# Hybrid transformer block with attention, linear recurrence and routed expert memory

A Trainium2 kernel in raw Bass, and a series of changes to it. Each change is traced through the code, then its result is given.

The kernel runs one block over 512 tokens: band and cross attention, a gated linear recurrence, a merge, and an expert layer that keeps 16 choices per head for each of 8 heads. Weights stream from HBM through ring slots, and the operands of large products are split into a high and a low float32r part before the matmuls. For the first 384 tokens the routes become dense tables: Vector builds one-hot rows in `ohA` and `ohB`, GpSimd multiplies `ohB` by the route weights, TensorE multiplies the two into PSUM banks, ScalarE copies the banks into `wt`, and the sync queue stores them to `table_dram`. The last 128 tokens gather their expert rows by indirect DMA instead. Counting semaphores such as `oh_a`, `oh_b`, `tab_mm` and `tab_copied` order the engines, with thresholds computed from the loop index.

## The inputs

The reference program's inputs, by name, type and shape:

~~~text
x: float32 [1, 512, 2048]
mem: float32 [1, 256, 2048]
norm1_g: float32 [2048]
w_in: float32 [2048, 4608]
attn_q_norm_g: float32 [128]
attn_k_norm_g: float32 [128]
rel_bias: float32 [8, 257]
conv_w: float32 [4, 512]
conv_b: float32 [512]
lru_wa: float32 [8, 64, 64]
lru_ba: float32 [512]
lru_wx: float32 [8, 64, 64]
lru_bx: float32 [512]
lru_lambda: float32 [512]
mem_norm_g: float32 [2048]
w_mem_kv: float32 [2048, 1024]
xq_norm_g: float32 [128]
xk_norm_g: float32 [128]
w_gate: float32 [2048, 6144]
b_gate: float32 [6144]
w_branch: float32 [2048, 2048]
w_o: float32 [2048, 2048]
norm2_g: float32 [2048]
w_peer_q: float32 [2048, 2048]
peer_keys: float32 [8, 2, 128, 128]
peer_u: float32 [16384, 2048]
peer_v: float32 [16384, 2048]
~~~

## The kernel

This version passes the check below. Parts that the changes do not touch are left out, as marked.

~~~python
from contextlib import ExitStack
import concourse.bass as bass
import numpy as np
from concourse import mybir
F32 = mybir.dt.float32
U32 = mybir.dt.uint32
F32R = mybir.dt.float32r
ALU = mybir.AluOpType
ACT = mybir.ActivationFunctionType
AX_X = mybir.AxisListType.X
P = 128
D = 2048
KC = D // P
S = 512
TT = S // P
MEM = 256
MT = MEM // P
CHUNK = 64
HA = 8
HC = 4
DH = 128
LC = 4
TAPS = 4
CLIP = 128
NREL = 2 * CLIP + 1
EXT = 3 * P
PH = 8
NKEYS = 128
TOPK = 16
JG = 8
NG = NKEYS // JG
ND = S - P
TG = TT - 1
TB = 32
NTB = ND // TB
HT = TB // 4
PAIRS = PH * TOPK
EPS = 1e-6
NEG = -1e30
LOWEST = -3.0e38
SCALE = float(DH) ** -0.5
SLOTS = 4
T_MK = 0
T_MV = T_MK + HC
T_LRU = T_MV + 4
T_QK = T_LRU + 2 * LC
N_QK = 2 * HA + HC
T_V = T_QK + N_QK
T_MIX = T_V + 8
T_WO = T_MIX + 4 * KC
T_PQ = T_WO + KC
S_QK = T_QK - T_LRU
S_V = T_V - T_LRU
S_MIX = T_MIX - T_LRU
S_WO = T_WO - T_LRU
T_EXP = T_PQ + 2 * PH
class Steps:
    def __init__(self, eng, sem):
        self.eng, self.sem, self.start, self.n, self.turn, self.per = eng, sem, 0, 0, None, 0
    def loop(self, turn, per, first=0):
        self.start, self.n, self.turn, self.per = self.start + self.n - first * per, 0, turn, per
    def end(self, turns):
        assert self.n == self.per, (self.n, self.per)
        self.start, self.n, self.turn = self.start + turns * self.per, 0, None
    def did(self, ins):
        ins.then_inc(self.sem, 1)
        self.n += 1
        return self.n
    def wait(self, n=None):
        n = self.start + (self.n if n is None else n)
        self.eng.wait_ge(self.sem, n if self.turn is None else self.turn * self.per + n)
def hybrid_block(nc, x_t, mem_t, g1, g2, gmem, head_g, w_memk, w_memv, w_qk, w_lru_in, w_v, rel_rev,
                 lru_w, lru_vec, w_mix, b_gate, w_o, w_pq, keys, w_exp, u_rows, v_rows, out_t):
    ctx = ExitStack()
    with ctx:
        def sb(name, shape, dt=F32):
            return ctx.enter_context(nc.sbuf_tensor(name, shape, dt))
        def sem(name):
            return ctx.enter_context(nc.semaphore(name))
        ones = sb("ones", [P, P])
        ident = sb("ident", [P, P])
        iota = sb("iota", [P, P])
        vecs = sb("vecs", [P, 3 * KC])
        hgain = sb("hgain", [P, 4])
# ... lines 85 to 93 left out
        QM, KV, QC, GL, XL = 0, 4096, 12288, 14336, 16384
        MK, MV, TZ, Z = 18448, 19472, 20496, 22544
        base = -(-nc.sbuf_base // 64) * 64
        def place(name, kib, dims, dt=F32):
            return nc.alloc_sbuf_tensor_at(name, [P, *dims], dt, offset=base + int(kib * 1024))
# ... lines 99 to 103 left out
        p_lo = place("p_lo", 88, [16, P], F32R)
        norm_hi = place("norm_hi", 0, [KC, S], F32R)
        norm_lo = place("norm_lo", 32, [KC, S], F32R)
        mix_hi = [place("mix_hi_a", 160, [12, S], F32R), place("mix_hi_b", 190.25, [4, S], F32R)]
        mix_lo = [place("mix_lo_a", 96, [HA, S], F32R), place("mix_lo_b", 152, [LC, S], F32R),
                  place("mix_lo_c", 144, [HC, S], F32R)]
        w_hi = [place(f"w_hi{i}", 80 + 16 * i, [16, P], F32R) for i in range(2)]
        w_lo = [place(f"w_lo{i}", 88 + 16 * i, [16, P], F32R) for i in range(2)]
        h_hi = place("h_hi", 32, [KC, S], F32R)
        h_lo = place("h_lo", 112, [KC, S], F32R)
        h_tok = place("h_tok", 32, [KC, S])[:, :, ND:]
        g_acc = place("g_acc", 112, [KC, S])[:, :, ND:]
        wt = [place(f"wt{i}", 80 + 16 * i, [NKEYS, TB]) for i in range(2)]
        ohA = [place(f"ohA{i}", 165 + 4 * i, [HT, P]) for i in range(2)]
        ohB = [place(f"ohB{i}", (156, 173, 177)[i], [HT, P]) for i in range(3)]
        gel_first = place("gel_first", 144, [JG, ND])
        act_hi = place("act_hi", 144, [JG, ND], F32R)
        act_lo = place("act_lo", 156, [JG, ND], F32R)
        wg = place("wg", 168, [NTB, JG, TB])
        gel = [place(f"gel{i}", 180 + 1.5 * i, [ND]) for i in range(2)]
        grow = [place(f"grow{i}", 183 + 8 * i, [D]) for i in range(2)]
        g_idx = place("g_idx", 200.5, [PAIRS], U32)
        g_w = place("g_w", 201, [PAIRS])
        g_dot = place("g_dot", 201.5, [PAIRS])
        g_act = place("g_act", 202, [PAIRS])
        g_col = [place(f"g_col{i}", 202.5 + i / 16, [1], U32) for i in range(2)]
        ident_r = place("ident_r", 203, [P], F32R)
        def at(offset, *dims):
            n = int(np.prod(dims))
            v = arena[:, offset:offset + n]
            if len(dims) == 1:
                return v
            names = "abcd"[:len(dims)]
            return v.rearrange(f"p ({' '.join(names)}) -> p {' '.join(names)}", **dict(zip(names[1:], dims[1:])))
        memT = at(QM, KC, MEM)
        xsq = at(KV, KC, S)
        msq = at(QC, KC, MEM)
        qT = at(QM, HA, S)
        kT = at(KV, HA, S)
        vA = at(KV + 4096, TT, HA * DH)
        qkc = at(QC, HC, S)
        gl = at(GL, LC, S)
        xl = at(XL, LC, S + TAPS - 1)
# ... lines 147 to 188 left out
        grec = at(MV + 64, TT * PH)
        routeT = at(XL, 3, ND)
        bank = [ctx.enter_context(nc.psum_tensor(f"bank{i}", [P, S], F32)) for i in range(8)]
        t_ps = [bank[4][:, :], bank[5][:, 0:3 * P], bank[6][:, 0:2 * P], bank[5][:, 3 * P:]]
        rel_dram = nc.dram_tensor("rel_ext", [P, HA, EXT], F32)
        table_dram = nc.dram_tensor("tables", [NTB, P, NKEYS * TB], F32).ap()
# ... lines 195 to 227 left out
                self.turned = sem(f"{n}_turned")
                self.probsT = sem(f"{n}_probsT")
                self.mixed = sem(f"{n}_mixed")
                self.out = sem(f"{n}_out")
        at_a, at_c = Attention("band"), Attention("cross")
        gate_ok, y_used, merged_ok = sem("gate_ok"), sem("y_used"), sem("merged_ok")
        x2_ok, x2_sq, x2_sum = sem("x2_ok"), sem("x2_sq"), sem("x2_sum")
        h2_ready = sem("h2_ready")
        h2_made, h2_hi = sem("h2_made"), sem("h2_hi")
        raw_in = [sem(f"raw_in{i}") for i in range(2)]
        split_hi, split_lo = sem("split_hi"), sem("split_lo")
        keys_in, pq_copied, pq_scores, sc_copied, sc_free = (
            sem("keys_in"), sem("pq_copied"), sem("pq_scores"), sem("sc_copied"), sem("sc_free"))
        g_shift, g_exp, route_ok, route_tr, route_copied = (
            sem("g_shift"), sem("g_exp"), sem("route_ok"), sem("route_tr"), sem("route_copied"))
        ident_ok, tok_mm, tok_copied = sem("ident_ok"), sem("tok_mm"), sem("tok_copied")
        acc_zero, gath_col, gath_free, gath_gelu, gath_act = (
            sem("acc_zero"), sem("gath_col"), sem("gath_free"), sem("gath_gelu"), sem("gath_act"))
        gath_in = [sem(f"gath_in{i}") for i in range(2)]
        tail_tr, tail_added = sem("tail_tr"), sem("tail_added")
        first_weighed, first_hi = sem("first_weighed"), sem("first_hi")
        oh_a, oh_j, oh_b = sem("oh_a"), sem("oh_j"), sem("oh_b")
        tab_mm, tab_copied = sem("tab_mm"), sem("tab_copied")
        tab_out = [sem(f"tab_out{i}") for i in range(2)]
        wg_in, u_gelu, act_part, act_ok, y_added = (
            sem("wg_in"), sem("u_gelu"), sem("act_part"), sem("act_ok"), sem("y_added"))
        out_done = sem("out_done")
        wait_held, pool_held = sem("wait_held"), sem("pool_held")
        dve_step, pool_step = sem("dve_step"), sem("pool_step")
        def band_s(e, q):
            return s_sb[e][:, s_at[q]:s_at[q + 1]]
        def cross_s(e, q):
            return s_sb[e][:, MEM * q:MEM * (q + 1)]
        def head_place(t, k):
            return arena[:, bass.ds((4 * t + k) * S + (t // 4) * (QC - 2 * HA * S), S)]
        def in_pairs(eng, heads, start, step):
            for e in range(2):
                start(e, e)
            with eng.Fori(0, heads // 2 - 1) as t:
                for e in range(2):
                    step(2 * t + e, e, True)
            for e in range(2):
                step(heads - 2 + e, e, False)
        def landed(eng, tile):
            eng.wait_ge(slot_in[tile % SLOTS], 16 * (tile // SLOTS + 1))
        block = ctx.enter_context(nc.Block())
        @block.sync
        def _(sync):
            def load(tile, src):
                if tile >= SLOTS:
                    sync.wait_ge(tile_done, tile - SLOTS + 1)
                slot = ring[tile % SLOTS][:, :, :].rearrange("p a b -> p (a b)")
                sync.dma_start(slot, src).then_inc(slot_in[tile % SLOTS], 16)
            def row(w, n):
                return w[bass.ds(n, 1)].rearrange("a p n -> p (a n)")
            for q in range(4):
                sync.dma_start(memT[:, 4 * q:4 * q + 4, :], mem_t[:, 4 * q:4 * q + 4, :]).then_inc(mem_in[q], 16)
# ... lines 285 to 291 left out
            def load_half(slot, src):
                sync.dma_start(ring[slot][:, :, :].rearrange("p a b -> p (a b)"), src).then_inc(pair_in[slot], 16)
            for k in range(2):
                sync.wait_ge(tile_done, T_MV + k + 1)
                load_half(k, w_lru_in[k])
            def load_pairs(w, split, first, turns):
                with sync.Fori(0, turns) as t:
                    for k in range(2):
                        sync.wait_ge(quarter_lo, 8 * t + 4 * (split + k + 1))
                        load_half(k, row(w, 2 * t + first + k))
            load_pairs(w_lru_in, 0, 2, LC - 1)
            load_pairs(w_qk, S_QK - 2, 0, N_QK // 2)
# ... lines 304 to 312 left out
            def load_raw(m, src):
                sync.wait_ge(split_lo, m - 1)
                sync.dma_start(ring[m_slot][:, :, :].rearrange("p a b -> p (a b)"), src).then_inc(raw_in[m_slot], 16)
# ... lines 316 to 321 left out
            for q in range(JG + 2):
                m_slot = q % 2
                load_raw(2 * PH + q, w_exp[q])
            with sync.Fori(0, NTB // 2) as t:
                for b in range(2):
                    sync.wait_ge(tab_copied, 16 * t + 8 * b + 8)
                    sync.dma_start(table_dram[bass.ds(2 * t + b, 1)].rearrange("a p n -> p (a n)"),
                                   wt[b][:, :, :].rearrange("p a b -> p (a b)")).then_inc(tab_out[b], 16)
            def load_tables(g):
                sync.dma_start(wg[:, :, :, :].rearrange("p a b c -> p a (b c)"),
                               table_dram[:, :, bass.ds(JG * TB * g, JG * TB)].rearrange("t p n -> p t n")
                               ).then_inc(wg_in, 16)
# ... lines 334 to 336 left out
            for b in range(2):
                sync.wait_ge(tab_out[b], 16 * (NTB // 2))
            with sync.Fori(1, NG) as g:
                sync.wait_ge(act_ok, JG * g)
# ... lines 341 to 350 left out
            sync.wait_ge(out_done, 16 * 8)
        @block.gpsimd
        def _(pool):
            nc.gpsimd.memset(ident[:, :], 0.0).then_inc(pool_step, 1)
            pool.iota(iota[:, :], [[1, P]], base=0, channel_multiplier=0,
                      allow_small_or_imprecise_dtypes=True).then_inc(const_made, 1)
            pool.wait_ge(pool_step, 1)
            pool.affine_select(out=ident[:, :], in_=ident[:, :], compare_op=ALU.not_equal, fill=1.0, base=0,
                               pattern=[[-1, P]], channel_multiplier=1).then_inc(const_made, 1)
            nc.gpsimd.memset(xl[:, :, 0:TAPS - 1], 0.0).then_inc(xl_zero, 1)
            nc.gpsimd.memset(lw, 0.0).then_inc(lw_zero, 1)
            def low_part(slot, number):
                for q in range(4):
                    part = slice(4 * q, 4 * q + 4)
                    pool.wait_ge(quarter_hi, 4 * number + q + 1)
                    nc.gpsimd.tensor_tensor(p_lo[:, part, :], ring[slot][:, part, :], p_hi[:, part, :].bitcast(F32),
                                            ALU.subtract).then_inc(quarter_lo, 1)
            with pool.Fori(0, S_MIX // 2) as t:
# ... lines 369 to 374 left out
            def stage(a, heads, q_of, v_of, v_tiles):
                def q_stage(h, e):
                    nc.gpsimd.tensor_copy(qs[e], q_of[:, bass.ds(h, 1), :].rearrange("p a s -> p (a s)")).then_inc(a.staged_q, 1)
                def v_stage(h, e):
                    nc.gpsimd.tensor_copy(vs[e][:, 0:v_tiles, :], v_of[:, :, bass.ds(h * DH, DH)]).then_inc(a.staged_v, 1)
                for e in range(2):
                    q_stage(e, e)
# ... lines 382 to 394 left out
            pool.wait_ge(merged_ok, KC)
            nc.gpsimd.memset(sumsq, 0.0).then_inc(x2_sum, 1)
            def add_square(c):
                pool.wait_ge(x2_ok, c + 1)
                pool.wait_ge(x2_sum, c + 1)
                xk = xT[:, bass.ds(c, 1), :].rearrange("p a s -> p (a s)")
                nc.gpsimd.tensor_tensor(sqx, xk, xk, ALU.mult).then_inc(x2_sq, 1)
                pool.wait_ge(x2_sq, c + 1)
                nc.gpsimd.tensor_tensor(sumsq, sumsq, sqx, ALU.add).then_inc(x2_sum, 1)
            with pool.Fori(0, KC // 2 - 1) as t:
                for k in range(2):
# ... lines 406 to 409 left out
                add_square(c)
            with pool.Fori(0, PH + JG // 2) as t:
                for b in range(2):
                    pool.wait_ge(split_hi, 2 * t + b + 1)
                    nc.gpsimd.tensor_tensor(w_lo[b][:, :, :], ring[b][:, :, :], w_hi[b][:, :, :].bitcast(F32),
                                            ALU.subtract).then_inc(split_lo, 1)
            def gather(number, rows, t):
                for b in range(2):
                    pool.wait_ge(gath_free, 2 * t + b + 1 + number * PAIRS)
                    nc.gpsimd.tensor_copy(g_col[b][:, :], g_idx[:, bass.ds(2 * t + b, 1)]).then_inc(gath_col, 1)
                    pool.wait_ge(gath_col, 2 * t + b + 1 + number * PAIRS)
                    pool.sem_inc(pool_held, 1)
                    pool.indirect_dma_start(grow[b][:, :], None, rows, bass.IndirectOffsetOnAxis(g_col[b][:, :], 0)
                                            ).then_inc(gath_in[b], 16)
            gather(0, u_rows, 0)
            def weigh_first(t, b):
                pool.wait_ge(tab_copied, 8 * t + 8)
                part = gel_first[:, :, bass.ds(TB * t, TB)]
                nc.gpsimd.tensor_tensor(part, part, wt[b][:, 0:JG, :], ALU.mult).then_inc(first_weighed, 1)
            pool.wait_ge(route_copied, 3)
            pool.wait_ge(u_gelu, JG)
            with pool.Fori(0, NTB // 6) as u:
                for i in range(6):
                    for q in range(4):
                        rows = ohB[(4 * i + q) % 3][:, :, :]
                        pool.wait_ge(oh_j, 24 * u + 4 * i + q + 1)
                        weights = routeT[:, 2, bass.ds(6 * TB * u + TB * i + HT * q, HT)]
                        nc.gpsimd.tensor_tensor(rows, rows, weights.unsqueeze(2).to_broadcast([P, HT, P]), ALU.mult
                                                ).then_inc(oh_b, 1)
                        if i and q == 1:
                            weigh_first(6 * u + i - 1, (i - 1) % 2)
                weigh_first(6 * u + 5, 1)
            with pool.Fori(1, PAIRS // 2) as t:
                gather(0, u_rows, t)
            with pool.Fori(0, PAIRS // 2) as t:
                gather(1, v_rows, t)
        @block.scalar
        def _(act_e):
            def f(out, in_, func=ACT.Copy, **kw):
                return nc.scalar.activation(out, in_, func, **kw)
            for dst, src in ((vecs[:, 0:KC], g1), (vecs[:, KC:2 * KC], g2), (vecs[:, 2 * KC:], gmem),
                             (hgain[:, :], head_g), (bgate[:, :], b_gate), (lvec[:, :, :], lru_vec)):
                act_e.dma_start(dst, src).then_inc(vec_in, 16)
            act_e.dma_start(rext[:, P - 1:], rel_rev).then_inc(rel_in, 16)
            act_e.wait_ge(lw_zero, 1)
            for side in range(2):
                for half in range(2):
                    sl = slice(64 * half, 64 * half + 64)
                    act_e.dma_start(lw[sl, side, :, sl], lru_w[side, half]).then_inc(lw_in, 16)
            for q in range(4):
                act_e.wait_ge(mem_in[q], 16)
                f(msq[:, 4 * q:4 * q + 4, :], memT[:, 4 * q:4 * q + 4, :], ACT.Square).then_inc(mem_sq, 1)
            act_e.wait_ge(const_made, 4)
# ... lines 463 to 467 left out
            def head_root(n, width, number):
                act_e.wait_ge(head_ss, number)
                f(rt[n % 2][:, 0:width], bank[4 + n % 2][:, 0:width], ACT.Sqrt, scale=1.0 / DH,
                  bias=eps[:, 0:1]).then_inc(head_rt, 1)
# ... lines 472 to 491 left out
            def high_part(slot, number, tiles, used, quarters=range(4)):
                act_e.wait_ge(pair_in[slot], 16 * tiles)
                for q in quarters:
                    if q < 3:
                        act_e.wait_ge(part_used, 3 * number + q - 2)
                    else:
                        act_e.wait_ge(tile_done, used)
                    part = slice(4 * q, 4 * q + 4)
                    f(p_hi[:, part, :], ring[slot][:, part, :]).then_inc(quarter_hi, 1)
# ... lines 501 to 509 left out
            act_e.dma_start(rel_dram.ap().rearrange("p h n -> h p n"),
                            rext[:, :].unsqueeze(1).to_broadcast([HA, P, EXT])).then_inc(rel_out, 16)
            def two_ahead(n, quarters=range(4)):
                high_part(n % 2, n + 2 - T_LRU, (n - T_LRU) // 2 + 2, n + 2, quarters)
            def gates(side, dst):
                for k in range(LC):
                    act_e.wait_ge(lru_mm, LC * side + k + 1)
                    f(dst[:, k, :], bank[4 + k][:, :], ACT.Sigmoid, bias=lvec[:, 5 + side, k:k + 1]).then_inc(lru_sig, 1)
# ... lines 518 to 536 left out
            act_e.wait_ge(h_ready, KC)
            def heads(t, first):
                for k in range(4):
                    act_e.wait_ge(tile_done, 4 * t + T_QK + k + 1)
# ... lines 541 to 555 left out
            act_e.wait_ge(rel_out, 16)
            act_e.dma_start(tb, bass.AP(rel_dram, P - 1, [[HA * EXT - 1, P], [EXT, HA], [1, 2 * P]])).then_inc(bias_in, 16)
            for half in range(2):
                for n in range(3):
# ... lines 560 to 566 left out
                def exps(h, e):
                    for q in range(TT):
                        act_e.wait_ge(a.shifted, TT * h + q + 1)
                        f(s_of(e, q), exp_in(e, q), ACT.Exp, bias=nmax[:, e, q:q + 1], scale=scale,
                          accum_out=ssum[:, e, q:q + 1]).then_inc(a.exped, 1)
                def copies(h, e, more):
                    act_e.wait_ge(a.mixed, h)
                    for kt in range(tiles):
                        act_e.wait_ge(a.turned, tiles * h + (tiles if kt else 1))
                        f(dst[kt], turned_ps[kt]).then_inc(a.probsT, 1)
                    if more:
                        exps(h + 2, e)
# ... lines 579 to 581 left out
            def next_tile(c, b, quarters=range(4)):
                high_part((b + 1) % 2, 4 * c + S_MIX + b + 1, 2 * c + (S_MIX + b + 1) // 2 + 1, 4 * c + T_MIX + b + 1,
                          quarters)
            def chunk_gates(c):
                for b in range(3):
                    next_tile(c, b)
                    act_e.wait_ge(tile_done, 4 * c + T_MIX + b + 1)
                    if b == 0:
                        act_e.wait_ge(merged_ok, c)
                    f(sig[:, b, :], bank[b][:, :], ACT.Sigmoid, bias=bgate[:, bass.ds(KC * b + c, 1)]
                      ).then_inc(gate_ok, 1)
            def merged_high(c):
                act_e.wait_ge(merged_ok, c + 1)
                f(h_hi[:, c, :], merged[:, c, :]).then_inc(m_hi_ok, 1)
# ... lines 596 to 610 left out
            act_e.dma_start(kys, keys).then_inc(keys_in, 16)
            def high(n, b, free):
                act_e.wait_ge(raw_in[b], 16 * (n // 2) + 16)
                if free:
                    act_e.wait_ge(tile_done, n + T_PQ - 1)
                f(w_hi[b][:, :, :], ring[b][:, :, :]).then_inc(split_hi, 1)
# ... lines 617 to 635 left out
            def high_in_turn(t, k):
                b = k % 2
                act_e.wait_ge(raw_in[b], 32 * t + 16 * (k // 2 + 1) + 16)
                act_e.wait_ge(tile_done, 4 * t + T_PQ + k + 1)
                f(w_hi[b][:, :, :], ring[b][:, :, :]).then_inc(split_hi, 1)
# ... lines 641 to 653 left out
            for k in range(3):
                act_e.wait_ge(route_tr, k + 1)
                f(routeT[:, k, :], bank[4 + k][:, 0:ND]).then_inc(route_copied, 1)
            with act_e.Fori(0, NTB // 2) as t:
                for b in range(2):
# ... lines 659 to 661 left out
                    for q in range(8):
                        act_e.wait_ge(tab_mm, 16 * t + 8 * b + q + 1)
                        f(wt[b][:, :, 4 * q:4 * q + 4].rearrange("p j t -> p t j"),
                          bank[q][:, :].rearrange("p (t j) -> p t j", t=4)).then_inc(tab_copied, 1)
                act_e.wait_ge(first_weighed, 2 * t + 1)
            act_e.wait_ge(tab_out[0], 16 * (NTB // 2))
            act_e.wait_ge(first_weighed, NTB - 1)
            high(2 * PH + JG, 0, True)
            act_e.wait_ge(first_weighed, NTB)
            for j in range(JG):
                f(act_lo[:, j, :], gel_first[:, j, :]).then_inc(first_hi, 1)
            act_e.wait_ge(tab_out[1], 16 * (NTB // 2))
            high(2 * PH + JG + 1, 1, True)
            def experts(g, last, steps=range(16)):
# ... lines 676 to 692 left out
        def _(dve):
# ... lines 694 to 704 left out
            dve.wait_ge(rel_in, 16)
            v.tensor_copy(rext[:, 0:P - 1], rext[:, P - 1:P].to_broadcast([HA, P - 1])).then_inc(rel_filled, 1)
            lam = lvec[:, 7, :]
            v.scalar_tensor_tensor(out=sp[:, 0, :], in0=lam, scalar=-1.0, in1=lam, op0=ALU.mult, op1=ALU.max).then_inc(lam_abs, 1)
            def head_norm(n, dst, width, gain, number):
                dve.wait_ge(head_rt, number)
                r = rt[n % 2][:, 0:width]
                st.did(v.reciprocal(r, r))
                st.wait()
                v.scalar_tensor_tensor(out=dst, in0=dst, scalar=gain, in1=r, op0=ALU.mult, op1=ALU.mult
                                       ).then_inc(head_ok, 1)
# ... lines 716 to 730 left out
            def step(ins):
                st.did(ins)
                st.wait()
# ... lines 734 to 831 left out
            def cross_scores(h, e):
                for q in range(TT):
                    dve.wait_ge(at_c.scores, TT * h + q + 1)
                    st.did(v.reduce_max(smax[:, e, q:q + 1], bank[q][:, 0:MEM], AX_X))
                    st.wait()
                    v.tensor_scalar(nmax[:, e, q:q + 1], smax[:, e, q:q + 1], -SCALE, None, ALU.mult).then_inc(at_c.shifted, 1)
# ... lines 838 to 855 left out
            def merged_low(c):
                dve.wait_ge(m_hi_ok, c + 1)
                v.tensor_tensor(h_lo[:, c, :], merged[:, c, :], h_hi[:, c, :].bitcast(F32), ALU.subtract
                                ).then_inc(m_ready, 1)
# ... lines 860 to 889 left out
                def pause():
                    st.wait()
                    dve.sem_inc(wait_held, 1)
# ... lines 893 to 904 left out
            with dve.Fori(0, PH // 2) as t:
                st.loop(t, 2 * (15 * TT + 12))
                for e in range(2):
                    for side in range(2):
# ... lines 909 to 911 left out
                        dve.sem_inc(sc_free, 1)
                    step(v.tensor_tensor(cand, sv[:, e, 0, :, :].unsqueeze(3).to_broadcast([P, TT, TOPK, TOPK]),
                                         sv[:, e, 1, :, :].unsqueeze(2).to_broadcast([P, TT, TOPK, TOPK]), ALU.add))
                    best16([(cand[:, m, :, :].rearrange("p a b -> p (a b)"), fv[:, m, :], fpos[:, m, :]) for m in range(TT)])
                    pos = fpos.rearrange("p a b -> p (a b)")
                    st.did(v.tensor_scalar(fa, pos, 4, None, ALU.logical_shift_right))
                    step(v.tensor_scalar(fb, pos, TOPK - 1, None, ALU.bitwise_and))
                    for side, which in ((0, fa), (1, fb)):
                        st.did(v.tensor_tensor(pick[:, side, :, :], which.unsqueeze(2).to_broadcast([P, TT * TOPK, TOPK]),
                                               iota[:, 0:TOPK].unsqueeze(1).to_broadcast([P, TT * TOPK, TOPK]), ALU.is_equal))
                    st.wait()
                    for side in range(2):
                        pk = pick[:, side, :, :].rearrange("p (m k) n -> p m k n", m=TT)
                        st.did(v.tensor_tensor(pk, pk, si[:, e, side, :, :].unsqueeze(2).to_broadcast([P, TT, TOPK, TOPK]), ALU.mult))
                    st.wait()
                    for side, dst in ((0, ires), (1, jres)):
                        st.did(v.reduce_sum(dst.rearrange("p m k -> p (m k)"), pick[:, side, :, :], AX_X))
                    st.wait()
                    for which, src in ((0, ires), (1, jres), (2, fv)):
                        dst = route[:, which, :, bass.ds(2 * t + e, 1), :].rearrange("p m a k -> p m (a k)")
                        st.did(v.tensor_scalar(dst, src, 0.0, None, ALU.add))
                    st.wait()
                st.end(PH // 2)
            gv = route[:, 2, :, :, :].rearrange("p m h k -> p (m h) k")
            step(v.reduce_max(gmx, gv, AX_X))
            v.tensor_tensor(gv, gv, gmx.unsqueeze(2).to_broadcast([P, TT * PH, TOPK]), ALU.subtract).then_inc(g_shift, 1)
            dve.wait_ge(g_exp, 1)
            step(v.reduce_sum(gsum, gv, AX_X))
            step(v.reciprocal(grec, gsum))
            v.tensor_tensor(gv, gv, grec.unsqueeze(2).to_broadcast([P, TT * PH, TOPK]), ALU.mult).then_inc(route_ok, 1)
            gi, gj, gw = (route[:, w, TG, :, :].rearrange("p h k -> p (h k)") for w in range(3))
            step(v.scalar_tensor_tensor(out=g_idx[:, :], in0=gi, scalar=float(NKEYS), in1=gj, op0=ALU.mult, op1=ALU.add))
            step(v.tensor_copy(g_w[:, :], gw))
            dve.wait_ge(route_tr, 3)
            dve.sem_inc(gath_free, 2)
            dve.wait_ge(tok_mm, 1)
            v.memset(g_acc, 0.0).then_inc(acc_zero, 1)
            dve.wait_ge(route_copied, 3)
            def one_hots(t, first):
                for k in range(12):
                    token = 3 * TB * t + HT * k
                    for which, made, rows, free in ((1, oh_j, ohB[k % 3], 3), (0, oh_a, ohA[k % 2], 2)):
                        if not first or k >= free:
                            dve.wait_ge(tab_mm, 24 * t + 2 * (k - free) + 2)
                        v.tensor_tensor(rows[:, :, :], iota[:, :].unsqueeze(1).to_broadcast([P, HT, P]),
                                        routeT[:, which, bass.ds(token, HT)].unsqueeze(2).to_broadcast([P, HT, P]),
                                        ALU.is_equal).then_inc(made, 1)
            one_hots(0, True)
            with dve.Fori(1, NTB // 3) as t:
                one_hots(t, False)
            def low(b, number):
                dve.wait_ge(split_hi, number)
                v.tensor_tensor(w_lo[b][:, :, :], ring[b][:, :, :], w_hi[b][:, :, :].bitcast(F32), ALU.subtract
                                ).then_inc(split_lo, 1)
            low(0, 2 * PH + JG + 1)
            for j in range(JG):
                dve.wait_ge(first_hi, j + 1)
                v.tensor_tensor(act_hi[:, j, :], gel_first[:, j, :], act_lo[:, j, :].bitcast(F32), ALU.subtract
                                ).then_inc(act_ok, 1)
            low(1, 2 * PH + JG + 2)
            dve.wait_ge(tok_copied, 4)
            def dot(g, q):
                dve.wait_ge(gath_in[q % 2], 128 * g + 16 * (q // 2) + 16)
                row = grow[q % 2][:, :].rearrange("p (a n) -> p a n", a=KC)
                v.scalar_tensor_tensor(out=row, in0=row, scalar=1.0, in1=h_tok, op0=ALU.mult, op1=ALU.mult,
                                       accum_out=g_dot[:, bass.ds(16 * g + q, 1)]).then_inc(gath_free, 1)
            def gather_add(g, q):
                dve.wait_ge(gath_in[q % 2], 128 * g + 16 * (q // 2) + 16)
                dve.wait_ge(gath_free, 16 * g + q + 2)
                row = grow[q % 2][:, :].rearrange("p (a n) -> p a n", a=KC)
                v.scalar_tensor_tensor(out=g_acc, in0=row, scalar=g_act[:, bass.ds(16 * g + q - PAIRS, 1)], in1=g_acc,
                                       op0=ALU.mult, op1=ALU.add).then_inc(gath_free, 1)
            def weigh(g, q):
                prod = gel[q % 2][:, :]
                v.tensor_tensor(prod.rearrange("p (a b) -> p a b", a=NTB), prod.rearrange("p (a b) -> p a b", a=NTB),
                                wg[:, :, q, :], ALU.mult).then_inc(act_part, 1)
                dve.wait_ge(act_part, 2 * JG * (g - 1) + 2 * q + 1)
                v.tensor_copy(act_hi[:, q, :], prod).then_inc(act_part, 1)
                dve.wait_ge(act_part, 2 * JG * (g - 1) + 2 * q + 2)
                v.tensor_tensor(act_lo[:, q, :], prod, act_hi[:, q, :].bitcast(F32), ALU.subtract).then_inc(act_ok, 1)
            def add_outputs(g, q):
                dve.wait_ge(tile_done, 16 * g + T_EXP + q + 1)
                for c in (2 * (q - JG), 2 * (q - JG) + 1):
                    v.tensor_tensor(xT[:, c, 0:ND], xT[:, c, 0:ND], bank[4 + c % 4][:, 0:ND], ALU.add).then_inc(y_added, 1)
            def experts(g, last, gathered):
                dve.wait_ge(wg_in, 16 * g)
                for q in range(16):
# ... lines 999 to 1001 left out
                    else:
                        add_outputs(g, q)
                    if not (last and q >= 14):
                        low(q % 2, 16 * g + q + 2 * PH + 3)
                    gathered(g, q)
# ... lines 1007 to 1020 left out
            for b in range(4):
                dve.wait_ge(tail_tr, b + 1)
                v.tensor_tensor(xT[:, 4 * b:4 * b + 4, ND:], xT[:, 4 * b:4 * b + 4, ND:],
                                bank[b][:, :].rearrange("p (a n) -> p a n", a=4), ALU.add).then_inc(tail_added, 1)
        @block.tensor
        def _(pe):
            def mm(out, lhsT, rhs, start=True, stop=True):
                return nc.tensor.matmul(out, lhsT, rhs, start=start, stop=stop)
            def project(n, out, rhs):
                landed(pe, n)
                for k in range(KC):
                    ins = mm(out, ring[n % SLOTS][:, k, :], rhs(k), start=(k == 0), stop=(k == KC - 1))
                ins.then_inc(tile_done, 1)
            def head_sum(n, width, number):
                pe.wait_ge(head_sq, number)
                mm(bank[4 + n % 2][:, 0:width], ones[:, :], sq[n % 2][:, 0:width]).then_inc(head_ss, 1)
# ... lines 1037 to 1069 left out
            def split_mm(out, wh, wl, rh, rl, start, stop):
                mm(out, wh, rh, start=start, stop=False)
                mm(out, wh, rl, start=False, stop=False)
                return mm(out, wl, rh, start=False, stop=stop)
            def project_split(number, out, r_hi, r_lo, between=None):
                for q in range(4):
                    pe.wait_ge(quarter_lo, 4 * number + q + 1)
                    for c in range(4 * q, 4 * q + 4):
                        ins = split_mm(out, p_hi[:, c, :], p_lo[:, c, :], r_hi[:, c, :], r_lo[:, c, :], c == 0, c == KC - 1)
                    ins.then_inc(part_used if q < 3 else tile_done, 1)
                    if q == 0 and between is not None:
                        between()
# ... lines 1082 to 1084 left out
            def lru_gates(side):
                pe.wait_ge(lw_in, 64)
                pe.wait_ge(conv_ok, LC)
                for k in range(LC):
                    if side:
                        pe.wait_ge(lru_sig, k + 1)
                    mm(bank[4 + k][:, :], lw[:, side, k, :], xc[:, k, :]).then_inc(lru_mm, 1)
# ... lines 1092 to 1095 left out
            def last_head(t, k):
                pe.wait_ge(head_rt, 4 * t + k + HC - 2)
                head_sum((k - 1) % 4, S, 4 * t + k + HC)
            def heads(t, first):
                for k in range(4):
                    if first:
# ... lines 1102 to 1127 left out
            def band_scores(h, e):
                pe.wait_ge(at_a.staged_q, h + 1)
                pe.wait_ge(at_a.taken, TT * h)
                for q in range(TT):
                    mm(bank[q][:, 0:(q + 1) * P], qs[e][:, q * P:(q + 1) * P],
                       kT[:, bass.ds(h, 1), 0:(q + 1) * P].rearrange("p a s -> p (a s)")).then_inc(at_a.scores, 1)
            def cross_scores(h, e):
                pe.wait_ge(at_c.staged_q, h + 1)
                pe.wait_ge(at_c.exped, TT * h)
                for q in range(TT):
                    mm(bank[q][:, 0:MEM], qs[e][:, q * P:(q + 1) * P],
                       mk[:, bass.ds(h, 1), :].rearrange("p a s -> p (a s)")).then_inc(at_c.scores, 1)
            def attention(a, heads, scores, turn, tiles, mix):
                def step(h, e, more):
# ... lines 1142 to 1154 left out
            def band_turn(e, q):
                for kt in range(q + 1):
                    ins = nc.tensor.transpose(t_ps[kt][:, (q - kt) * P:(q - kt + 1) * P],
                                              band_s(e, q)[:, kt * P:(kt + 1) * P], ident[:, :])
                    if q == TT - 1:
                        ins.then_inc(at_a.turned, 1)
            def cross_turn(e, q):
                for kt in range(MT):
                    ins = nc.tensor.transpose(bank[4 + kt][:, q * P:(q + 1) * P], cross_s(e, q)[:, kt * P:(kt + 1) * P],
                                              ident[:, :])
                    if q == TT - 1:
                        ins.then_inc(at_c.turned, 1)
# ... lines 1167 to 1172 left out
            with pe.Fori(0, KC) as c:
# ... lines 1174 to 1177 left out
                pe.wait_ge(branch_ready, KC)
                first = (0, HA, HA + LC, KC)
                for n in range(KC):
                    if n % 4 == 0:
                        pe.wait_ge(quarter_lo, 16 * c + 4 * (S_MIX + 3) + n // 4 + 1)
                    b = 2 if n >= first[2] else int(n >= first[1])
                    ins = split_mm(bank[3 + b][:, :], p_hi[:, n, :], p_lo[:, n, :], branch_hi[n], branch_lo[n],
                                   n == first[b], n + 1 == first[b + 1])
                    if n % 4 == 3:
                        ins.then_inc(part_used if n < KC - 1 else tile_done, 1)
# ... lines 1188 to 1195 left out
            def scores(n, k):
                pe.wait_ge(pq_copied, n + 1)
                for m in range(TT):
                    ins = mm(bank[4 + k][:, m * P:(m + 1) * P], qp[:, k, m * P:(m + 1) * P],
                             kys[:, bass.ds(n, 1), :].rearrange("p a n -> p (a n)"))
                ins.then_inc(pq_scores, 1)
            def queries(t, first):
                for k in range(4):
                    b = k % 2
                    pe.wait_ge(split_lo, 4 * t + k + 1)
                    for c in range(KC):
                        pe.wait_ge(h2_ready, c + 1)
                        ins = split_mm(bank[k][:, :], w_hi[b][:, c, :], w_lo[b][:, c, :], h_hi[:, c, :], h_lo[:, c, :],
                                       c == 0, c == KC - 1)
                        if c == KC // 2 - 1 and not (first and k == 0):
                            if not first:
                                pe.wait_ge(sc_copied, 4 * t + k - 4)
                            scores(4 * t + k - 1, (k - 1) % 4)
# ... lines 1214 to 1225 left out
            def u_products(g):
                for j in range(JG):
                    b = j % 2
                    pe.wait_ge(split_lo, 16 * g + 2 * PH + j + 1)
                    pe.wait_ge(u_gelu, JG * g + max(j - 3, 0))
                    for c in range(KC):
                        ins = split_mm(bank[j % 4][:, 0:ND], w_hi[b][:, c, :], w_lo[b][:, c, :],
                                       h_hi[:, c, 0:ND], h_lo[:, c, 0:ND], c == 0, c == KC - 1)
                    ins.then_inc(tile_done, 1)
            pe.wait_ge(tok_copied, 4)
            u_products(0)
            pe.wait_ge(route_ok, 1)
            pe.wait_ge(sc_copied, 2 * PH)
            for w in range(3):
                for m in range(TG):
                    ins = nc.tensor.transpose(bank[4 + w][:, m * P:(m + 1) * P],
                                              route[:, w, m, :, :].rearrange("p h k -> p (h k)"), ident[:, :])
                ins.then_inc(route_tr, 1)
            pe.wait_ge(route_copied, 3)
            pe.wait_ge(u_gelu, JG)
            def tables(t, first):
                for k in range(12):
                    pe.wait_ge(oh_a, 12 * t + k + 1)
                    pe.wait_ge(oh_b, 12 * t + k + 1)
                    for b in (2 * k, 2 * k + 1):
                        if not first or b >= 8:
                            pe.wait_ge(tab_copied, 24 * t + b - 7)
                        for n in range(4):
                            row = 4 * (b % 2) + n
                            ins = mm(bank[b % 8][:, n * P:(n + 1) * P], ohA[k % 2][:, row, :], ohB[k % 3][:, row, :])
                        ins.then_inc(tab_mm, 1)
            tables(0, True)
            with pe.Fori(1, NTB // 3) as t:
                tables(t, False)
            pe.wait_ge(tab_copied, 8 * NTB)
            def v_products(g, a_hi, a_lo):
                for c in range(KC):
                    b = (c // 2) % 2
                    if c % 2 == 0:
                        pe.wait_ge(split_lo, 16 * g + 2 * PH + JG + c // 2 + 1)
                    pe.wait_ge(y_added, KC * g + max(c - 3, 0))
                    for j in range(JG):
                        if c == 0:
                            pe.wait_ge(act_ok, JG * g + j + 1)
                        part = JG * (c % 2) + j
# ... lines 1271 to 1283 left out
def stationary(w):
    k, n = w.shape
    return np.ascontiguousarray(w.reshape(k // P, P, n // P, P).transpose(2, 1, 0, 3)).reshape(n // P, P, -1)
def moving(w):
    k, n = w.shape
    v = w.reshape(4, 4, P, n // 512, 512).transpose(3, 0, 2, 1, 4)
    return np.ascontiguousarray(v).reshape(-1, P, 2048)
def by_partition(vec):
    return np.ascontiguousarray(vec.reshape(-1, P).T)
# ... lines 1293 to 1318 left out
def kernel(**inputs):
# ... lines 1320 to 1323 left out
    args = [nc.dram_tensor(n, v.shape, mybir.dt.from_np(v.dtype), kind="ExternalInput").ap() for n, v in arrays.items()]
    out_t = nc.dram_tensor("out_t", (P, KC, S), F32, kind="ExternalOutput").ap()
# ... lines 1326 to 1330 left out
~~~

## The check

Each version is built for the chip and then run in the instruction-level simulator with its race detector on. The run must end, and the outputs must be finite and agree with the reference within bounds. A version can fail by a data race (a PSUM bank conflict among them), a semaphore race, a deadlock, NaN or inf, wrong values, a read of memory that it has not written, or a refusal by the build. The simulator fills memory that was never written with NaN and refuses most reads of bytes that still belong to an earlier tile.

## Change 1, to the kernel above

~~~diff
--- before.py
+++ after.py
@@ -122,6 +122,7 @@
         wg = place("wg", 168, [NTB, JG, TB])
         gel = [place(f"gel{i}", 180 + 1.5 * i, [ND]) for i in range(2)]
         grow = [place(f"grow{i}", 183 + 8 * i, [D]) for i in range(2)]
+        rst = [place(f"rst{i}", 199 + 0.375 * i, [3, TB]) for i in range(2)]
         g_idx = place("g_idx", 200.5, [PAIRS], U32)
         g_w = place("g_w", 201, [PAIRS])
         g_dot = place("g_dot", 201.5, [PAIRS])
@@ -246,7 +247,7 @@
         gath_in = [sem(f"gath_in{i}") for i in range(2)]
         tail_tr, tail_added = sem("tail_tr"), sem("tail_added")
         first_weighed, first_hi = sem("first_weighed"), sem("first_hi")
-        oh_a, oh_j, oh_b = sem("oh_a"), sem("oh_j"), sem("oh_b")
+        oh_i, oh_a, oh_b = sem("oh_i"), sem("oh_a"), sem("oh_b")
         tab_mm, tab_copied = sem("tab_mm"), sem("tab_copied")
         tab_out = [sem(f"tab_out{i}") for i in range(2)]
         wg_in, u_gelu, act_part, act_ok, y_added = (
@@ -428,17 +429,9 @@
                 nc.gpsimd.tensor_tensor(part, part, wt[b][:, 0:JG, :], ALU.mult).then_inc(first_weighed, 1)
             pool.wait_ge(route_copied, 3)
             pool.wait_ge(u_gelu, JG)
-            with pool.Fori(0, NTB // 6) as u:
-                for i in range(6):
-                    for q in range(4):
-                        rows = ohB[(4 * i + q) % 3][:, :, :]
-                        pool.wait_ge(oh_j, 24 * u + 4 * i + q + 1)
-                        weights = routeT[:, 2, bass.ds(6 * TB * u + TB * i + HT * q, HT)]
-                        nc.gpsimd.tensor_tensor(rows, rows, weights.unsqueeze(2).to_broadcast([P, HT, P]), ALU.mult
-                                                ).then_inc(oh_b, 1)
-                        if i and q == 1:
-                            weigh_first(6 * u + i - 1, (i - 1) % 2)
-                weigh_first(6 * u + 5, 1)
+            with pool.Fori(0, NTB // 2) as u:
+                for i in range(2):
+                    weigh_first(2 * u + i, i)
             with pool.Fori(1, PAIRS // 2) as t:
                 gather(0, u_rows, t)
             with pool.Fori(0, PAIRS // 2) as t:
@@ -949,13 +942,22 @@
             dve.wait_ge(route_copied, 3)
             def one_hots(t, first):
                 for k in range(12):
-                    token = 3 * TB * t + HT * k
-                    for which, made, rows, free in ((1, oh_j, ohB[k % 3], 3), (0, oh_a, ohA[k % 2], 2)):
-                        if not first or k >= free:
-                            dve.wait_ge(tab_mm, 24 * t + 2 * (k - free) + 2)
-                        v.tensor_tensor(rows[:, :, :], iota[:, :].unsqueeze(1).to_broadcast([P, HT, P]),
-                                        routeT[:, which, bass.ds(token, HT)].unsqueeze(2).to_broadcast([P, HT, P]),
-                                        ALU.is_equal).then_inc(made, 1)
+                    block, q = k // 4, k % 4
+                    if q == 0:
+                        v.tensor_copy(rst[block % 2][:, :, :], routeT[:, :, bass.ds(3 * TB * t + TB * block, TB)]
+                                      ).then_inc(oh_i, 1)
+                    if not first or k >= 2:
+                        dve.wait_ge(tab_mm, 24 * t + 2 * (k - 2) + 2)
+                    if q == 0:
+                        dve.wait_ge(oh_i, 3 * t + block + 1)
+                    rows = rst[block % 2]
+                    v.tensor_tensor(ohA[k % 2][:, :, :], iota[:, :].unsqueeze(1).to_broadcast([P, HT, P]),
+                                    rows[:, 0, HT * q:HT * q + HT].unsqueeze(2).to_broadcast([P, HT, P]),
+                                    ALU.is_equal).then_inc(oh_a, 1)
+                    for i in range(HT):
+                        c = HT * q + i
+                        v.tensor_scalar(ohB[k % 3][:, i, :], iota[:, :], rows[:, 1, c:c + 1], rows[:, 2, c:c + 1],
+                                        ALU.is_equal, ALU.mult).then_inc(oh_b, 1)
             one_hots(0, True)
             with dve.Fori(1, NTB // 3) as t:
                 one_hots(t, False)
@@ -1246,7 +1248,7 @@
             def tables(t, first):
                 for k in range(12):
                     pe.wait_ge(oh_a, 12 * t + k + 1)
-                    pe.wait_ge(oh_b, 12 * t + k + 1)
+                    pe.wait_ge(oh_b, 12 * HT * t + HT * k + HT)
                     for b in (2 * k, 2 * k + 1):
                         if not first or b >= 8:
                             pe.wait_ge(tab_copied, 24 * t + b - 7)
~~~

The change moves the weighting of `ohB` from the GpSimd queue into the Vector engine's `one_hots`, which reads each block's routes from a copy in one of two `rst` buffers. Two things are to be checked: whether each copy into `rst[block % 2]` is ordered after every read of that buffer's previous block, and whether the `oh_b` count awaited in `tables` covers all writes to `ohB[k % 3]`.

`rst[block % 2]` gives blocks 0, 1 and 2 of a trip the buffers 0, 1 and 0, so block 2 of one trip and block 0 of the next share `rst[0]`. Block 2 is k = 8 to 11, and each of those steps reads `rst[0]` in one `ohA` build and eight `tensor_scalar` builds. At t = 1 the copy into `rst[0]` stands above the `tab_mm` wait of its own step. The last wait before it is that of k = 11 at t = 0, for 2 * 9 + 2 = 20. `tables` adds two per step, so 20 covers steps 0 to 9, and step 9 awaited `oh_a` 10 and `oh_b` 80, which reach Vector's work only through k = 9.

`oh_b` rises by eight per step, and `12 * HT * t + HT * k + HT` counts all eight rows, so that place holds.

No semaphore covers the reads of k = 10 and 11. The Trainium skill's VectorE page calls the flush between ops no data-visibility fence. The copy therefore overwrites `rst[0]` unordered against the `ohA[0]` build of k = 10, the first such read.

Verdict: it fails with a data race.

Result: the version failed with a data race.

~~~text
RaceCondition: Single-core race (core 0)
WRITE(rst0_88) without proper synchronization with prior op READ(rst0_88) which is DVE instruction #1296, but this WRITE is only synchronized with DVE instructions through #1295.
Prior Instruction I-4216 : DVE TensorTensor wait:S[tab_mm]>=18 out=[dt.float32@ohA0_75_set:[[1024, 128], [1, 1024]]] in=[dt.float32@iota_set:[[128, 128], [0, 8], [1, 128]], dt.float32@rst0_88_set+16:[[96, 128], [1, 8], [0, 128]]] op=AluOpType.is_equal  update:S[oh_a]++1
Current Instruction I-4240 : DVE TensorCopy out=[dt.float32@rst0_88_set:[[96, 128], [1, 96]]] in=[dt.float32@arena_55_set:R[DVE_tmp_4247][[26640, 128], [384, 3], [1, 32]]]  update:S[oh_i]++1
~~~

## Change 2, to the kernel above

~~~diff
--- before.py
+++ after.py
@@ -122,6 +122,7 @@
         wg = place("wg", 168, [NTB, JG, TB])
         gel = [place(f"gel{i}", 180 + 1.5 * i, [ND]) for i in range(2)]
         grow = [place(f"grow{i}", 183 + 8 * i, [D]) for i in range(2)]
+        rst = [place(f"rst{i}", 199 + 0.375 * i, [3, TB]) for i in range(3)]
         g_idx = place("g_idx", 200.5, [PAIRS], U32)
         g_w = place("g_w", 201, [PAIRS])
         g_dot = place("g_dot", 201.5, [PAIRS])
@@ -246,7 +247,7 @@
         gath_in = [sem(f"gath_in{i}") for i in range(2)]
         tail_tr, tail_added = sem("tail_tr"), sem("tail_added")
         first_weighed, first_hi = sem("first_weighed"), sem("first_hi")
-        oh_a, oh_j, oh_b = sem("oh_a"), sem("oh_j"), sem("oh_b")
+        oh_i, oh_a, oh_b = sem("oh_i"), sem("oh_a"), sem("oh_b")
         tab_mm, tab_copied = sem("tab_mm"), sem("tab_copied")
         tab_out = [sem(f"tab_out{i}") for i in range(2)]
         wg_in, u_gelu, act_part, act_ok, y_added = (
@@ -428,17 +429,9 @@
                 nc.gpsimd.tensor_tensor(part, part, wt[b][:, 0:JG, :], ALU.mult).then_inc(first_weighed, 1)
             pool.wait_ge(route_copied, 3)
             pool.wait_ge(u_gelu, JG)
-            with pool.Fori(0, NTB // 6) as u:
-                for i in range(6):
-                    for q in range(4):
-                        rows = ohB[(4 * i + q) % 3][:, :, :]
-                        pool.wait_ge(oh_j, 24 * u + 4 * i + q + 1)
-                        weights = routeT[:, 2, bass.ds(6 * TB * u + TB * i + HT * q, HT)]
-                        nc.gpsimd.tensor_tensor(rows, rows, weights.unsqueeze(2).to_broadcast([P, HT, P]), ALU.mult
-                                                ).then_inc(oh_b, 1)
-                        if i and q == 1:
-                            weigh_first(6 * u + i - 1, (i - 1) % 2)
-                weigh_first(6 * u + 5, 1)
+            with pool.Fori(0, NTB // 2) as u:
+                for i in range(2):
+                    weigh_first(2 * u + i, i)
             with pool.Fori(1, PAIRS // 2) as t:
                 gather(0, u_rows, t)
             with pool.Fori(0, PAIRS // 2) as t:
@@ -949,13 +942,22 @@
             dve.wait_ge(route_copied, 3)
             def one_hots(t, first):
                 for k in range(12):
-                    token = 3 * TB * t + HT * k
-                    for which, made, rows, free in ((1, oh_j, ohB[k % 3], 3), (0, oh_a, ohA[k % 2], 2)):
-                        if not first or k >= free:
-                            dve.wait_ge(tab_mm, 24 * t + 2 * (k - free) + 2)
-                        v.tensor_tensor(rows[:, :, :], iota[:, :].unsqueeze(1).to_broadcast([P, HT, P]),
-                                        routeT[:, which, bass.ds(token, HT)].unsqueeze(2).to_broadcast([P, HT, P]),
-                                        ALU.is_equal).then_inc(made, 1)
+                    block, q = k // 4, k % 4
+                    if not first or k >= 2:
+                        dve.wait_ge(tab_mm, 24 * t + 2 * (k - 2) + 2)
+                    if q == 0:
+                        v.tensor_copy(rst[block][:, :, :], routeT[:, :, bass.ds(3 * TB * t + TB * block, TB)]
+                                      ).then_inc(oh_i, 1)
+                    if q == 0:
+                        dve.wait_ge(oh_i, 3 * t + block + 1)
+                    rows = rst[block]
+                    v.tensor_tensor(ohA[k % 2][:, :, :], iota[:, :].unsqueeze(1).to_broadcast([P, HT, P]),
+                                    rows[:, 0, HT * q:HT * q + HT].unsqueeze(2).to_broadcast([P, HT, P]),
+                                    ALU.is_equal).then_inc(oh_a, 1)
+                    for i in range(HT):
+                        c = HT * q + i
+                        v.tensor_scalar(ohB[k % 3][:, i, :], iota[:, :], rows[:, 1, c:c + 1], rows[:, 2, c:c + 1],
+                                        ALU.is_equal, ALU.mult).then_inc(oh_b, 1)
             one_hots(0, True)
             with dve.Fori(1, NTB // 3) as t:
                 one_hots(t, False)
@@ -1246,7 +1248,7 @@
             def tables(t, first):
                 for k in range(12):
                     pe.wait_ge(oh_a, 12 * t + k + 1)
-                    pe.wait_ge(oh_b, 12 * t + k + 1)
+                    pe.wait_ge(oh_b, 12 * HT * t + HT * k + HT)
                     for b in (2 * k, 2 * k + 1):
                         if not first or b >= 8:
                             pe.wait_ge(tab_copied, 24 * t + b - 7)
~~~

The change moves the weighting of `ohB` from the GpSimd queue into the Vector engine's `one_hots`, which copies each block's routes into one of three `rst` buffers, after a `tab_mm` wait from the second block on. Two things are to be checked: whether every slot of `ohB` is rewritten only after the matmuls that read it, and whether that `tab_mm` wait orders each copy into `rst[block]` after its last reads.

The matmuls of step k in `tables` read `ohB[k % 3]`, and Vector writes that slot again at step k + 3. The wait there, `dve.wait_ge(tab_mm, 24 * t + 2 * (k - 2) + 2)`, meets two increments per step and so covers every step through k + 1. Since 12 is a multiple of 3, the rotation carries across trips: at t = 1, k = 0 the threshold 22 covers steps 0 to 10, and the last reader of `ohB[0]` was step 9. The Trainium skill's TensorE page has matmuls end in program order, so each slot is rewritten after its readers.

The copy into `rst[block]` stands below that wait, at k = 4 * block. At t = 1 the thresholds 22, 30 and 38 cover steps through 10, 14 and 18, while the three buffers were last read in steps 0–3, 4–7 and 8–11. Each covered step's matmuls awaited `oh_a` and all eight `oh_b` increments, the nine Vector ops that read `rst`. Later trips shift both sides by 12 steps. The new values are read only after `oh_i` reaches `3 * t + block + 1`, one increment per block.

Verdict: it passes the check.

Result: the version passed the check.

## Change 3, on top of change 2

~~~diff
--- before.py
+++ after.py
@@ -943,6 +943,9 @@
             def one_hots(t, first):
                 for k in range(12):
                     block, q = k // 4, k % 4
+                    if q == 0:
+                        v.tensor_copy(rst[block % 2][:, :, :], routeT[:, :, bass.ds(3 * TB * t + TB * block, TB)]
+                                      ).then_inc(oh_i, 1)
                     if not first or k >= 2:
                         dve.wait_ge(tab_mm, 24 * t + 2 * (k - 2) + 2)
                     if q == 0:
~~~

The change adds, at the head of each block in `one_hots`, a copy of the block's routes into `rst[block % 2]`, which also increments `oh_i`. Two things are to be checked: whether the wait on `oh_i` still implies that the copy into `rst[block]` has completed before it is read, and whether the added copy is ordered against the earlier reads and writes of `rst[block % 2]`.

Each block now issues two copies that increment `oh_i`, six per trip, while the wait still asks for `3 * t + block + 1`. For block 0 of the first trip it asks for 1, which one of the two copies supplies. For block 1 it asks for 2, which block 0's pair already supplies, so neither copy into `rst[1]` need have landed when its rows are read. The wait no longer implies the copy, and the Trainium skill's VectorE page says that the flush between ops does not make a same-engine read-after-write safe.

That fault is met second. At t = 0, k = 0 the added copy writes `rst[block % 2]`, which is `rst[0]`, and the copy of the version it starts from then writes `rst[block]`, also `rst[0]`. The only wait between them is under `if not first or k >= 2:`, which is false here, and the `oh_i` wait comes below both.

Two writes of the same 96 values per partition thus have no semaphore between them, before any one-hot is built. On a chip this pair alone would do no harm, since both carry the same columns of `routeT`, but it is a data race under the check.

Verdict: it fails with a data race.

Result: the version failed with a data race.

~~~text
RaceCondition: Single-core race (core 0)
WRITE(rst0_88) without proper synchronization with prior op WRITE(rst0_88) which is DVE instruction #1203, but this WRITE is only synchronized with DVE instructions through #1201.
Prior Instruction I-4112 : DVE TensorCopy wait:S[route_copied]>=3 out=[dt.float32@rst0_88_set:[[96, 128], [1, 96]]] in=[dt.float32@arena_55_set+16384:[[26640, 128], [384, 3], [1, 32]]]  update:S[oh_i]++1
Current Instruction I-4113 : DVE TensorCopy out=[dt.float32@rst0_88_set:[[96, 128], [1, 96]]] in=[dt.float32@arena_55_set+16384:[[26640, 128], [384, 3], [1, 32]]]  update:S[oh_i]++1
~~~
